# A change to a kernel

A Trainium2 kernel in raw Bass. Each change is traced through the code before it is run; then its result is given, and at the end why.

## The inputs

From the reference program:

~~~python
D_MODEL = 1024
BATCH = 1
SEQ = 256
DEPTH = 2
DEC_BATCH = 8
DEC_SEQ = 16
PAST_LEN = 512
CHUNK = 64
QBLK = 128
N_MIXERS = 2
N_MLA = (DEPTH + 1) // 2
N_RET = DEPTH // 2
MLA_HEADS = D_MODEL // 128
QK_NOPE = 128
QK_ROPE = 64
V_HEAD = 128
Q_LORA = 3 * D_MODEL // 8
KV_LORA = D_MODEL // 4
MLA_SCALE = (QK_NOPE + QK_ROPE) ** -0.5
RET_HEADS = 4
RET_DK = D_MODEL // RET_HEADS
RET_DV = 2 * D_MODEL // RET_HEADS
FFN_DIM = 256 * ((8 * D_MODEL // 3 + 255) // 256)
EPS = 1e-6
ROPE_THETA = 10000.0
kernel_name = 'mla_retention_macaron_stream_step'
_drawn_inputs = setup_inputs
def setup_inputs(seed: int = 0) -> dict:
    key = jax.random.key(seed)
    ks = iter(jax.random.split(key, 40))
    D, F = D_MODEL, FFN_DIM
    def nrm(shape, scale=1.0):
        return jax.random.normal(next(ks), shape, jnp.float32) * scale
    def gain(shape):
        return 1.0 + 0.01 * jax.random.normal(next(ks), shape, jnp.float32)
    return {
        'x_prompt': nrm((BATCH, SEQ, D)),
        'x_sample': nrm((DEC_BATCH, DEC_SEQ, D)),
        'cache_ckv': nrm((N_MLA, DEC_BATCH, PAST_LEN, KV_LORA)),
        'cache_kpe': nrm((N_MLA, DEC_BATCH, PAST_LEN, QK_ROPE)),
        'state_ret': nrm((N_RET, DEC_BATCH, RET_HEADS, RET_DK, RET_DV)),
        'norm_ffn1': gain((DEPTH, D)),
        'w_ffn1_gate': nrm((DEPTH, D, F), D ** -0.5),
        'w_ffn1_up': nrm((DEPTH, D, F), D ** -0.5),
        'w_ffn1_down': nrm((DEPTH, F, D), F ** -0.5),
        'norm_mix': gain((DEPTH, D)),
        'w_dq': nrm((N_MLA, D, Q_LORA), D ** -0.5),
        'q_norm': gain((N_MLA, Q_LORA)),
        'w_uq': nrm((N_MLA, Q_LORA, MLA_HEADS * (QK_NOPE + QK_ROPE)), Q_LORA ** -0.5),
        'w_dkv': nrm((N_MLA, D, KV_LORA + QK_ROPE), D ** -0.5),
        'kv_norm': gain((N_MLA, KV_LORA)),
        'w_uk': nrm((N_MLA, KV_LORA, MLA_HEADS, QK_NOPE), KV_LORA ** -0.5),
        'w_uv': nrm((N_MLA, KV_LORA, MLA_HEADS, V_HEAD), KV_LORA ** -0.5),
        'w_o_mla': nrm((N_MLA, MLA_HEADS * V_HEAD, D), (MLA_HEADS * V_HEAD) ** -0.5),
        'w_ret_in': nrm((N_RET, D, 2 * RET_HEADS * RET_DK + 2 * RET_HEADS * RET_DV), D ** -0.5),
        'ret_gn': gain((N_RET, RET_HEADS * RET_DV)),
        'w_ret_out': nrm((N_RET, RET_HEADS * RET_DV, D), (RET_HEADS * RET_DV) ** -0.5),
        'norm_ffn2': gain((DEPTH, D)),
        'w_ffn2_gate': nrm((DEPTH, D, F), D ** -0.5),
        'w_ffn2_up': nrm((DEPTH, D, F), D ** -0.5),
        'w_ffn2_down': nrm((DEPTH, F, D), F ** -0.5),
        'norm_final': gain((D,)),
    }
def setup_inputs(seed=0):
    import zlib
    import numpy as np
    out = dict(_drawn_inputs(seed))
    spreads = {}
    factors = {'norm_ffn1': 6.905,
     'norm_mix': 3.635,
     'q_norm': 8.0,
     'kv_norm': 5.83,
     'ret_gn': 64.0,
     'norm_ffn2': 21.911,
     'norm_final': 31.365}
    for name, (base, spread) in spreads.items():
        noise = np.random.default_rng([zlib.crc32(name.encode()), seed]).standard_normal(out[name].shape)
        drawn = base * np.exp(spread * noise) if base else spread * noise
        out[name] = jnp.asarray(drawn.astype(out[name].dtype))
    for name, factor in factors.items():
        out[name] = (out[name] * factor).astype(out[name].dtype)
    return out
~~~

## The kernel

This version passes the check below. Parts that the changes do not touch are left out, as marked.

~~~python
from contextlib import ExitStack
import concourse.bass as bass
import numpy as np
from concourse import mybir
from concourse.alu_op_type import AluOpType as ALU
F32 = mybir.dt.float32
F32R = mybir.dt.float32r
ACT = mybir.ActivationFunctionType
AX = mybir.AxisListType
P = 128
D_MODEL, SEQ, DEPTH, DEC_BATCH, DEC_SEQ, PAST_LEN = 1024, 256, 2, 8, 16, 512
CHUNK, QBLK = 64, 128
MLA_HEADS, NOPE, ROPE, Q_LORA, KV_LORA = D_MODEL // 128, 128, 64, 3 * D_MODEL // 8, D_MODEL // 4
MLA_SCALE = (NOPE + ROPE) ** -0.5
RET_HEADS = 4
RET_DK, RET_DV = D_MODEL // RET_HEADS, 2 * D_MODEL // RET_HEADS
# ... lines 17 to 19 left out
T = SEQ + DEC_BATCH * DEC_SEQ
TT = T // P
# ... lines 22 to 24 left out
KV = KV_LORA // P
# ... lines 26 to 37 left out
def stream_kernel(nc, a, out):
    ctx = ExitStack()
    with ctx:
        def sb(name, shape, dt=F32, where=ctx):
            return where.enter_context(nc.sbuf_tensor(name, shape, dt))
# ... lines 43 to 48 left out
        def sem(name):
            if name not in sems:
                sems[name] = ctx.enter_context(nc.semaphore(name))
            return sems[name]
        X = sb("X", [P, KD, T])
        XH = sb("XH", [P, KD, T], F32R)
        XL = sb("XL", [P, KD, T], F32R)
        RAW = sb("RAW", [P, 2, SLOT])
# ... lines 57 to 59 left out
        ident = sb("ident", [P, P])
# ... lines 61 to 65 left out
        bank = [ctx.enter_context(nc.psum_tensor(f"bank{i}", [P, 512], F32)) for i in range(8)]
        gate_ps, up_ps, down_ps, norm_ps, misc_ps = bank[0:2], bank[2:4], bank[4:6], bank[6], bank[7]
# ... lines 68 to 80 left out
        def load(sp, c, s, pieces):
            if not (isinstance(c, int) and c < 2):
                sp.wait_ge(lo_done, c - 1)
            for (lo, hi), src in pieces:
                dst = RAW[:, s, lo:hi].rearrange("p (k n) -> p k n", n=src.shape[2])
# ... lines 86 to 143 left out
        def gain_rows(name, li):
            src = a[name][li] if li is not None else a[name]
            return src.rearrange("(k p) -> k p", p=P)
        def start_sp(sp, ffn):
# ... lines 148 to 157 left out
            for name, li in GAINS[1:]:
                src = gain_rows(name, li)
# ... lines 160 to 208 left out
        class Ffn:
# ... lines 210 to 240 left out
            def pe(self, pe):
                def gate_pair(i, first):
                    for j in (0, 1):
                        s = (self.c0 + j) % 2
                        pe.wait_ge(lo_done, self.c0 + j + 2 * i + 1)
                        for part, ps in ((0, gate_ps[j]), (1, up_ps[j])):
                            if not first:
                                pe.wait_ge(self.act_done if part else self.scaled, 2 * i + (self.n0 + j - 1))
                            def w(W, k):
                                at = (part * KD + k) * P
# ... lines 251 to 282 left out
            def act(self, act):
                def gate_pair(i, widths):
                    for j in (0, 1):
# ... lines 286 to 290 left out
                        act.activation(tile(AH, n), au[:, j, :], ACT.Copy).then_inc(self.ah_done, 1)
# ... lines 292 to 316 left out
            def dve(self, dve):
                def gate_pair(i, widths):
                    for j in (0, 1):
# ... lines 320 to 323 left out
                        dve.tensor_tensor(gs[:, j, :], gate_ps[j][:, 0:T], rsb[:, 0:T], ALU.mult).then_inc(self.scaled, 1)
                        dve.wait_ge(self.silu_scaled, n + (self.n0 + 1))
                        dve.wait_ge(multiplied, c + 1)
                        dve.tensor_tensor(au[:, j, :], up_ps[j][:, 0:T], si[:, j, :], ALU.mult).then_inc(self.act_done, 1)
# ... lines 328 to 359 left out
            def pool(self, pool):
                pool.wait_ge(sem("rs"), self.s + 1)
                with pool.Fori(0, KF // 2) as i:
                    for j in (0, 1):
                        pool.wait_ge(self.silu_done, 2 * i + (self.n0 + j + 1))
                        pool.tensor_tensor(si[:, j, :], si[:, j, :], rsb[:, 0:T], ALU.mult).then_inc(self.silu_scaled, 1)
                norm_sums_pool(pool, self.s + 1)
        TOKEN_COLUMNS = slice(T, T + TT)
        def gain_y(act, m):
            act.wait_ge(sem(f"x_ready{N_NORMS - 1}"), m + 1)
            act.activation(gs[:, m % 2, :], X[:, m, :], ACT.Copy, scale=gain(FINAL_GAIN + m)).then_inc(sem("y_gained"), 1)
        def turn_y(pe, m, slot):
# ... lines 372 to 374 left out
            for t in range(TT):
                mm = pe.transpose(gate_ps[slot][:, t * P:(t + 1) * P], gs[:, slot, t * P:(t + 1) * P], ident[:, :])
            mm.then_inc(sem("y_turned"), 1)
        def take_y(act, m):
            act.wait_ge(sem("y_turned"), m + 1)
            act.activation(ytok[:, :, m * P:(m + 1) * P],
                           gate_ps[m % 2][:, 0:T].rearrange("p (t n) -> p t n", n=P), ACT.Copy).then_inc(sem("y_taken"), 1)
# ... lines 382 to 384 left out
        def end_act(act):
# ... lines 386 to 388 left out
            act.activation(ytok[:, 1, :], ytok[:, 1, :], ACT.Copy, scale=rsb[:, T + 1:T + 2]).then_inc(sem("y_done1"), 1)
        def end_dve(dve):
# ... lines 391 to 393 left out
            for t in (0, 2):
                dve.tensor_scalar(ytok[:, t, :], ytok[:, t, :], rsb[:, T + t:T + t + 1], None, ALU.mult).then_inc(sem("y_done0"), 1)
        def end_sp(sp):
            for t in range(TT):
                sp.wait_ge(sem(f"y_done{t % 2}"), t // 2 + 1)
                dst = out["y_prompt"][0, t * P:(t + 1) * P, :] if t < SEQ // P else \
                    out["y_sample"].rearrange("b s d -> (b s) d")
                sp.dma_start(dst, ytok[:, t, :]).then_inc(sem("stored"), 16)
        NP = SEQ // QBLK
        SC = NP * (NP + 1) // 2 * QBLK
        NC = PAST_LEN // P
# ... lines 405 to 423 stand in the diff
                cqh = sb("cqh", [P, KQ, T], F32R, r1)
                cql = sb("cql", [P, KQ, T], F32R, r1)
                ckv = sb("ckv", [P, KV, T], F32, r1)
                pe_raw = sb("pe_raw", [P, T], F32, r1)
                pe_cos = sb("pe_cos", [P, T], F32, r1)
                pe_sin = sb("pe_sin", [P, T], F32, r1)
                rq = sb("rq", [P, T], F32, r1)
                rkv = sb("rkv", [P, T], F32, r1)
                acc_q = sb("acc_q", [P, T], F32, r1)
                acc_kv = sb("acc_kv", [P, T], F32, r1)
            with ExitStack() as r2:
# ... lines 435 to 449 stand in the diff
            def __init__(self, s, c0, next_widths):
                self.s, self.c0 = s, c0
                self.widths = [SLOT] * 3 + [KQ * UQ] * 4 + [SLOT] * (KD // 2) + list(next_widths)
            def look_act(self, act, q):
                c = self.c0 + q + 2
# ... lines 455 to 459 left out
            def sp(self, sp):
# ... lines 461 to 474 left out
                sp.dma_start(wuk[:, :, :], a["w_uk"][0].rearrange("(k p) h n -> p k (h n)", p=P)).then_inc(sem("wuk_in"), 16)
# ... lines 476 to 480 left out
            def sp_attention(self, sp):
                sp.wait_ge(multiplied, self.c0 + 7)
                sp.wait_ge(sem("m_rope"), 3 + 3 * 4)
                for b in range(DEC_BATCH):
                    if b == NCB:
                        for t in range(TT):
                            sp.wait_ge(sem("m_tok"), t + 1)
                            for o, n, lo, hi in (("ckv", KV_LORA, 0, KV_LORA), ("kpe", ROPE, KV_LORA, LR)):
                                if t < SEQ // P:
                                    dst = out[f"new_{o}_prompt"][0, 0, t * P:(t + 1) * P, :]
                                else:
                                    dst = out[f"new_{o}_sample"][0].rearrange("b s d -> (b s) d")
                                sp.dma_start(dst, tok[:, t, lo:hi]).then_inc(sem("stored"), 16)
                    if b >= NCB:
                        sp.wait_ge(sem("m_olat"), b - NCB + 1)
                    sp.dma_start(cc[:, b % NCB, :, :],
                                 a["cache_ckv"][0, b].rearrange("(p k) d -> p k d", k=NC)).then_inc(sem(f"cc_in{b % NCB}"), 16)
                    sp.dma_start(cp[:, b % NCB, :, :],
                                 a["cache_kpe"][0, b].rearrange("(p k) d -> p k d", k=NC)).then_inc(sem(f"cc_in{b % NCB}"), 16)
            def pe(self, pe):
# ... lines 501 to 519 left out
                def q_sum():
                    pe.wait_ge(sem("m_acc_q"), KQ)
                    pe.matmul(norm_ps[:, 0:T], ones[:, :], acc_q[:, :], start=True, stop=True).then_inc(sem("m_ssq"), 1)
                pe.wait_ge(sem("m_proj"), 2)
                projection(2, KD, XH, XL, two, False, q_sum)
                def rotate(n):
# ... lines 526 to 530 left out
                    pe.matmul(misc_ps[:, 0:T], rot, pe_raw[:, :], start=True, stop=True).then_inc(sem("m_turned"), 1)
                for g in range(4):
                    q, s = 3 + g, (c0 + 3 + g) % 2
                    pe.wait_ge(lo_done, c0 + q + 1)
                    for part in range(3):
# ... lines 536 to 542 left out
                        if part == 1 and g == 0:
                            pe.wait_ge(sem("m_acc_kv"), KV)
                            pe.wait_ge(sem("m_var_q"), 1)
                            pe.matmul(norm_ps[:, 0:T], ones[:, :], acc_kv[:, :], start=True, stop=True).then_inc(sem("m_sskv"), 1)
# ... lines 547 to 554 left out
                for g in range(KD // 2):
# ... lines 556 to 560 left out
                    for part, ps in enumerate((gate_ps[g % 2], up_ps[g % 2])):
                        def w(W, k):
                            return two(W[:, s, :], part, k)
                        for k in range(KD):
                            if g == 0 and part == 0:
                                pe.wait_ge(sem("m_ol"), MLA_HEADS + k // 4 + 1)
# ... lines 567 to 574 left out
            def pe_prompt(self, pe):
                pe.wait_ge(sem("wuk_in"), 16)
# ... lines 577 to 585 left out
                pe.wait_ge(sem("m_ckvT"), KV)
                pe.wait_ge(sem("m_rope"), 3)
# ... lines 588 to 595 left out
                for t in range(TT):
# ... lines 597 to 604 left out
                    pe.transpose(ps[:, KV_LORA:KV_LORA + P], kpT[:, t * P:(t + 1) * P], ident[:, :]).then_inc(sem("m_tok_turned"), 1)
# ... lines 606 to 614 left out
                def scores(h):
                    pe.wait_ge(sem("m_kn"), h + 1)
                    if h == 0:
                        pe.wait_ge(sem("m_rope"), 3 + 3 * 4)
                    if h >= 2:
                        pe.wait_ge(sem("m_exp"), 2 * (h - 1))
                    ps = up_ps[h % 2]
                    at = 0
                    for blk in range(NP):
                        n, q0 = (blk + 1) * QBLK, blk * QBLK
                        pe.matmul(ps[:, at:at + n], qn[:, h, q0:q0 + QBLK], kn[:, h % 2, 0:n], start=True, stop=False)
                        mm = pe.matmul(ps[:, at:at + n], qp[:, h, q0:q0 + QBLK], kpT[:, 0:n], start=False, stop=True)
                        at += n
                    mm.then_inc(sem("m_scores"), 1)
                def turn(h):
                    pe.wait_ge(sem("m_pr"), 2 * (h + 1))
                    if h < 2:
                        pe.wait_ge(sem("m_tok"), TT)
                    if h >= 2:
                        pe.wait_ge(sem("m_prT"), h - 1)
                    for i in range(SC // P):
                        mm = pe.transpose(down_ps[h % 2][:, i * P:(i + 1) * P], pr[:, h % 2, i * P:(i + 1) * P], ident[:, :])
                    mm.then_inc(sem("m_prTurned"), 1)
                def mix(h):
                    ps = (norm_ps, misc_ps)[h % 2]
                    pe.wait_ge(sem("m_prT"), h + 1)
                    if h < 2:
                        pe.wait_ge(sem("m_val_out"), 4)
                    if h >= 2:
                        pe.wait_ge(sem("m_ol"), h - 1)
                    at = 0
                    for blk in range(NP):
                        for k in range(blk + 1):
                            mm = pe.matmul(ps[:, blk * QBLK:(blk + 1) * QBLK], val[:, k, h * P:(h + 1) * P],
                                           prT[:, h % 2, at:at + P], start=(k == 0), stop=(k == blk))
                            at += P
                    mm.then_inc(sem("m_mixed"), 1)
                def sample_queries(i):
# ... lines 653 to 737 stand in the diff
                        h = 4 * i + e
                        for t in range(KV):
                            mm = pe.matmul(ps[:, e * P:(e + 1) * P], wuv[:, t, h * P:(h + 1) * P], lat[:, t, :, h, :],
                                           start=(t == 0), stop=(t == KV - 1))
                    mm.then_inc(sem("m_vout"), 1)
            def act(self, act):
                for q in range(3):
# ... lines 745 to 748 left out
                    for t in ((0, 1), (2,), ())[q]:
                        act.wait_ge(sem("m_proj"), t + 1)
                        act.activation(cqh[:, t, :], cq[:, t, :], ACT.Copy, scale=gain(Q_GAIN + t)).then_inc(sem("m_cqh"), 1)
# ... lines 752 to 756 left out
                for i, ps in enumerate((gate_ps[0], gate_ps[1], up_ps[0], up_ps[1])):
                    act.wait_ge(sem("m_wukT"), i + 1)
                    act.activation(wukT[:, 2 * i:2 * i + 2, :].rearrange("p h n -> p (h n)"), ps[:, :], ACT.Copy).then_inc(sem("m_wukT_out"), 1)
                act.wait_ge(sem("m_rope"), 3 + 3 * 4)
                for i, ps in enumerate((down_ps[0], down_ps[1], norm_ps, misc_ps)):
                    act.wait_ge(sem("m_val"), i + 1)
                    act.activation(val[:, i // 2, (i % 2) * 512:(i % 2 + 1) * 512], ps[:, :], ACT.Copy).then_inc(sem("m_val_out"), 1)
                for t in range(TT):
                    act.wait_ge(sem("m_tok_turned"), t + 1)
                    act.activation(tok[:, t, :], down_ps[t % 2][:, 0:LR], ACT.Copy).then_inc(sem("m_tok"), 1)
                def sample_queries(i):
                    act.wait_ge(sem("m_qlat"), i + 1)
                    ps = (gate_ps[0], gate_ps[1], up_ps[0], up_ps[1])[i]
                    for t in range(KV):
# ... lines 771 to 780 stand in the diff
                            act.wait_ge(sem("m_scores"), i - 1)
                        act.activation(kn[:, i % 2, :], gate_ps[i % 2][:, 0:SEQ], ACT.Copy).then_inc(sem("m_kn"), 1)
                    h = i - 3
# ... lines 784 to 789 stand in the diff
                        if h >= 2:
                            act.wait_ge(sem("m_mixed"), h - 1)
                        act.activation(prT[:, h % 2, :], down_ps[h % 2][:, 0:SC], ACT.Copy).then_inc(sem("m_prT"), 1)
                    h = i - 1
                    if 0 <= h < MLA_HEADS:
                        act.wait_ge(sem("m_negmax"), h + 1)
                        if h >= 2:
                            act.wait_ge(sem("m_prTurned"), h - 1)
                        at = 0
                        for blk in range(NP):
                            n = (blk + 1) * QBLK
                            act.activation(pr[:, h % 2, at:at + n], up_ps[h % 2][:, at:at + n], ACT.Exp,
# ... lines 802 to 832 stand in the diff
                                   ACT.Copy).then_inc(sem("m_oh"), 1)
                for q in range(7, 6 + KD // 2):
                    self.look_act(act, q)
                act.wait_ge(sem("stored"), 16 * 2 * TT)
                act.wait_ge(multiplied, self.c0 + self.N_CHUNKS)
# ... lines 838 to 841 left out
            def dve(self, dve):
# ... lines 843 to 845 left out
                def root(ss, name, n):
                    dve.wait_ge(sem(ss), 1)
                    dve.tensor_scalar(var[:, 0:T], norm_ps[:, 0:T], 1.0 / n, EPS, ALU.mult, ALU.add).then_inc(sem(name), 1)
                    dve.wait_ge(sem(name), 1)
                    dve.reciprocal(var[:, 0:T], var[:, 0:T]).then_inc(sem(name), 1)
                for q in range(3):
                    for part in range(2):
# ... lines 853 to 856 left out
                        dve.tensor_tensor(targets[t], (gate_ps, up_ps)[part][q % 2][:, 0:T], rsb[:, 0:T], ALU.mult)\
                           .then_inc(sem("m_proj"), 1)
                    self.look_dve(dve, q)
                    for t in ((0, 1), (2,), ())[q]:
                        dve.wait_ge(sem("m_cqh"), t + 1)
                        dve.scalar_tensor_tensor(cql[:, t, :], cq[:, t, :], gain(Q_GAIN + t), cqh[:, t, :].bitcast(F32),
                                                 ALU.mult, ALU.subtract).then_inc(sem("m_cql"), 1)
                def turned_by_sin(n):
# ... lines 865 to 867 left out
                        dve.wait_ge(sem("m_rope"), 3 * n)
                    dve.wait_ge(sem("m_turned"), n + 1)
                    dve.tensor_tensor(pe_sin[:, :], misc_ps[:, 0:T], msin, ALU.mult).then_inc(sem("m_turn_read"), 1)
                turned_by_sin(0)
                dve.wait_ge(sem("m_rq"), 1)
                for g in range(4):
                    q = 3 + g
                    for part in range(3):
                        dve.wait_ge(*((multiplied, c0 + q + 1) if part == 2 else (sem("m_part0"), 3 + 2 * g + part + 1)))
                        if part == 2:
                            dve.wait_ge(sem("m_rope"), 3 * g + 1)
                        dst = qn[:, 2 * g + part, :] if part < 2 else pe_raw[:, :]
                        dve.tensor_tensor(dst, (gate_ps, up_ps, down_ps)[part][q % 2][:, 0:T], rq[:, :], ALU.mult)\
# ... lines 881 to 885 left out
                    turned_by_sin(g + 1)
                    if g >= 2:
                        self.look_dve(dve, q)
                    if g == 1:
                        dve.wait_ge(sem("m_rkv"), 1)
# ... lines 891 to 898 stand in the diff
                                          ALU.subtract).then_inc(sem("m_ol"), 1)
                    h = i - 1
                    if 0 <= h < MLA_HEADS:
                        dve.wait_ge(sem("m_scores"), h + 1)
                        at = 0
                        for blk in range(NP):
                            n = (blk + 1) * QBLK
                            dve.tensor_reduce(stat[:, h % 2, blk:blk + 1], up_ps[h % 2][:, at:at + n], AX.X, ALU.max)\
                               .then_inc(sem("m_max"), 1)
                            at += n
                        dve.wait_ge(sem("m_max"), 2 * (h + 1))
                        dve.tensor_scalar(stat[:, h % 2, 2:4], stat[:, h % 2, 0:2], -MLA_SCALE, None, ALU.mult)\
                           .then_inc(sem("m_negmax"), 1)
                        dve.wait_ge(sem("m_exp"), 2 * (h + 1))
                        dve.reciprocal(stat[:, h % 2, 6:8], stat[:, h % 2, 4:6]).then_inc(sem("m_inv"), 1)
                        dve.wait_ge(sem("m_inv"), h + 1)
                        at = 0
                        for blk in range(NP):
                            n = (blk + 1) * QBLK
# ... lines 918 to 952 stand in the diff
                                      XH[:, 4 * i:4 * i + 4, SEQ:T].bitcast(F32), ALU.subtract).then_inc(sem("m_ol"), 1)
                for g in range(KD // 2):
                    for part in range(2):
                        m = 2 * g + part
                        dve.wait_ge(*((multiplied, c0 + 7 + g + 1) if part else (sem("m_o_part0"), g + 1)))
                        dve.tensor_tensor(X[:, m, :], X[:, m, :], (gate_ps, up_ps)[part][g % 2][:, 0:T], ALU.add)\
# ... lines 959 to 961 left out
                dve.wait_ge(sem("stored"), 16 * 2 * TT)
# ... lines 963 to 966 left out
            def pool(self, pool):
                pool.wait_ge(multiplied, self.c0)
                pool.wait_ge(sem("acc"), KD * (self.s + 1))
                pool.memset(qp[ROPE:P, :, :], 0.0).then_inc(sem("m_mask"), 1)
                pool.memset(kpT[ROPE:P, :], 0.0).then_inc(sem("m_mask"), 1)
                for blk in range(NP):
                    row, q0 = MASK_ROW[blk], blk * QBLK
                    pool.wait_ge(sem("m_mask"), 2 + 2 * blk)
                    pool.memset(qp[row:row + 1, :, q0:q0 + CHUNK], 1.0).then_inc(sem("m_mask"), 1)
                    pool.wait_ge(sem("m_mask"), 3 + 2 * blk)
                    pool.memset(kpT[row:row + 1, q0 + CHUNK:q0 + QBLK], -1e30).then_inc(sem("m_mask"), 1)
                pool.wait_ge(sem("m_mask"), 2 + 2 * NP)
                for name, src, n, total, ready in (("q", cq, KQ, acc_q, 0), ("kv", ckv, KV, acc_kv, KQ)):
                    for t in range(n):
# ... lines 981 to 983 left out
                        dst = sq[:, 0, :] if t else total[:, :]
                        pool.tensor_tensor(dst, src[:, t, :], src[:, t, :], ALU.mult)\
                            .then_inc(sem(f"m_sq_{name}" if t else f"m_acc_{name}"), 1)
                        if t:
                            pool.wait_ge(sem(f"m_sq_{name}"), t)
                            pool.tensor_tensor(total[:, :], total[:, :], sq[:, 0, :], ALU.add).then_inc(sem(f"m_acc_{name}"), 1)
                for n in range(5):
                    outs = [(0, qp[0:ROPE, 2 * n - 2, :]), (ROPE, qp[0:ROPE, 2 * n - 1, :])] if n else [(ROPE, kpT[0:ROPE, :])]
# ... lines 992 to 994 left out
                        pool.wait_ge(sem("m_rope"), 3 * n)
                    pool.wait_ge(sem("m_proj"), 6 + 3 * n)
                    pool.tensor_tensor(pe_cos[:, :], pe_raw[:, :], mcos, ALU.mult).then_inc(sem("m_rope"), 1)
                    pool.wait_ge(sem("m_rope"), 3 * n + 1)
                    pool.wait_ge(sem("m_turn_read"), n + 1)
                    for lo, dst in outs:
# ... lines 1001 to 1014 stand in the diff
        PAIR = 2 * DEC_SEQ
        PAIRS = DEC_BATCH // 2
        N_NEW = D * (DEC_BATCH + 1)
        HC = 4 * P + P + 8
        DECAY, XI, ZETA = slice(0, 4 * P), slice(4 * P, 5 * P), 5 * P
        G16 = ZETA + 4
        with ExitStack() as r:
# ... lines 1022 to 1028 left out
            vh = sb("vh", [P, TT, HV], F32R, r)
            vl = sb("vl", [P, TT, HV], F32R, r)
# ... lines 1031 to 1035 left out
            qz = sb("qz", [P, D, DEC_BATCH * PAIR], F32, r)
            st = sb("st", [P, DEC_BATCH, D, HV], F32, r)
            nsp = sb("nsp", [P, D, HV], F32, r)
            on = sb("on", [P, TT, HV], F32, r)
# ... lines 1040 to 1043 left out
        class Retention:
# ... lines 1045 to 1066 left out
            def sp(self, sp):
# ... lines 1068 to 1084 left out
                def load_states(h, of):
                    for b in of:
                        sp.dma_start(st[:, b, :, :], head_of(a["state_ret"][0, b], h)).then_inc(self.st_in[b % 2], 16)
                def store_states(h, group):
                    for b in self.ORDER[3 * group:3 * group + 3]:
                        sp.wait_ge(sem("r_ns"), N_NEW * h + (2 * PAIRS * (b % 2) + PAIRS + b // 2 + 1))
                        sp.dma_start(head_of(out["new_state_sample"][0, b], h), st[:, b, :, :]).then_inc(self.stored[group], 16)
# ... lines 1092 to 1145 left out
            def pe_head(self, pe, h):
# ... lines 1147 to 1168 left out
                for t, ps in enumerate(self.TURNED_K):
                    for d in range(D):
                        at = (t % 2 * D + d) * P
# ... lines 1172 to 1188 left out
                pe.wait_ge(sem("r_vl"), TT * h + TT)
# ... lines 1190 to 1199 left out
                def new_states(part):
# ... lines 1201 to 1205 left out
                    if part == 0:
                        pe.wait_ge(sem("r_kl"), 4 * h + 4)
                        pe.wait_ge(sem("r_on"), TT * h + 1)
# ... lines 1209 to 1224 left out
                def turn(e):
                    for t in range(TT):
                        mm = pe.transpose(self.TURNED_O[e][:, t * P:(t + 1) * P], on[:, t, e * P:(e + 1) * P], ident[:, :])
                    mm.then_inc(sem("r_o_turned"), 1)
# ... lines 1229 to 1485 left out
def constants():
# ... lines 1487 to 1492 left out
    turn, half = np.zeros((P, P), f), ROPE // 2
# ... lines 1494 to 1500 left out
    scale = RET_DK ** -0.5
# ... lines 1502 to 1504 left out
    for g in lg:
        prompt = np.where(i >= p, np.exp(g * np.maximum(i - p, 0)), 0.0) * scale
        mine = (p // DEC_SEQ == j // DEC_SEQ) & (j % DEC_SEQ >= s)
        sample = np.where(mine, np.exp(g * np.maximum(j % DEC_SEQ - s, 0)), 0.0) * scale
# ... lines 1509 to 1536 left out
~~~

## The check

Each version is built for the chip and then run in the instruction-level simulator with its race detector on. The run must end, and the outputs must be finite and agree with the reference within bounds. A version can fail by a data race, a semaphore race, a deadlock, NaN or inf, wrong values, a read of memory that it has not written, or a refusal by the build. The simulator fills memory that was never written with NaN and refuses most reads of bytes that still belong to an earlier tile. The race detector takes semaphore waits and drains, with what follows from them, as order. Queue order serves between TensorE's matmuls and transposes, except in the row-tile case below; on another engine it does not order a compute instruction's write after an earlier compute instruction's read, whatever the distance. It also counts as data races, when nothing orders them, two engines on one PSUM bank and 32-partition quadrant, reads included; two matmuls from different row tiles of one tiling mode into one bank and quadrant; and two Pool instructions in which different Q7 cores both read or both write the same 16 partitions, the cores being counted from each operand's start partition. A wait on an engine's compute instruction covers its earlier compute instructions. Most reads of SBUF or PSUM bytes last written under another tensor's name are refused, padding included.

## Change 1, to the kernel above

~~~diff
--- before.py
+++ after.py
@@ -405,19 +405,26 @@
         HQ = MLA_HEADS * DEC_SEQ
         PAST, NEW = slice(0, PAST_LEN), slice(PAST_LEN, PAST_LEN + P)
         LR = KV_LORA + ROPE
+        HP = PAST_LEN // 2
+        KW = HP + DEC_SEQ
+        CACHE_ORDER = tuple(range(0, NC, 2)) + tuple(range(1, NC, 2))
         MASK_ROW = (ROPE, ROPE + 32)
         with ExitStack() as r:
             mtab = sb("mtab", [P, P + 2 * T], F32, r)
             rot, mcos, msin = mtab[:, 0:P], mtab[:, P:P + T], mtab[:, P + T:P + 2 * T]
-            qn = sb("qn", [P, MLA_HEADS, T], F32, r)
+            with ExitStack() as ru:
+                qn = sb("qn", [P, MLA_HEADS, T], F32, ru)
+                wuk = sb("wuk", [P, KV, D_MODEL], F32, ru)
+            with ExitStack() as ru:
+                kt = sb("kt", [P, 2, KV + 1, 2 * KW], F32, ru)
+                ps_ = sb("ps_", [P, 2, PAST_LEN + P], F32, ru)
             qp = sb("qp", [P, MLA_HEADS, T], F32, r)
-            ckvT = sb("ckvT", [P, KV, T], F32, r)
-            kpT = sb("kpT", [P, T], F32, r)
+            kall = sb("kall", [P, KV + 1, T], F32, r)
+            ckvT, kpT = kall[:, 0:KV, :], kall[:, KV, :]
             tok = sb("tok", [P, TT, LR], F32, r)
-            wuk = sb("wuk", [P, KV, D_MODEL], F32, r)
             wuv = sb("wuv", [P, KV, D_MODEL], F32, r)
             wukT = sb("wukT", [P, MLA_HEADS, KV_LORA], F32, r)
-            qps = sb("qps", [ROPE, DEC_BATCH, MLA_HEADS, DEC_SEQ], F32, r)
+            qps = sb("qps", [P, 2, DEC_BATCH, MLA_HEADS, DEC_SEQ], F32, r)
             lat = sb("lat", [P, KV, DEC_BATCH, MLA_HEADS, DEC_SEQ], F32, r)
             with ExitStack() as r1:
                 cq = sb("cq", [P, KQ, T], F32, r1)
@@ -435,15 +442,13 @@
                 NCB = 4
                 cc = sb("cc", [P, NCB, NC, KV_LORA], F32, r2)
                 cp = sb("cp", [P, NCB, NC, ROPE], F32, r2)
-                stat = sb("stat", [P, 2, 8], F32, r2)
+                stat = sb("stat", [P, 2, 10], F32, r2)
                 with ExitStack() as r3:
                     val = sb("val", [P, NP, D_MODEL], F32, r3)
                     kn = sb("kn", [P, 2, SEQ], F32, r3)
                     pr = sb("pr", [P, 2, SC], F32, r3)
                     prT = sb("prT", [P, 2, SC], F32, r3)
                 with ExitStack() as r3:
-                    kt = sb("kt", [P, 2, KV + 1, PAST_LEN], F32, r3)
-                    ps_ = sb("ps_", [P, 2, PAST_LEN + P], F32, r3)
                     psT = sb("psT", [P, 2, PAST_LEN + P], F32, r3)
         class Mla:
             N_CHUNKS = 7 + KD // 2
@@ -653,85 +658,102 @@
                     ps = (gate_ps[0], gate_ps[1], up_ps[0], up_ps[1])[i]
                     if i == 0:
                         pe.wait_ge(sem("m_kn"), MLA_HEADS)
-                    if i == 2:
-                        pe.wait_ge(sem("m_exp"), 2 * MLA_HEADS)
+                    if i >= 2:
+                        pe.wait_ge(sem("m_exp"), 2 * (MLA_HEADS - 3 + i))
                     for t in range(KV):
                         for e in range(2):
                             h = 2 * i + e
                             mm = pe.matmul(ps[:, (t * 2 + e) * P:(t * 2 + e + 1) * P], wukT[:, h, t * P:(t + 1) * P],
                                            qn[:, h, SEQ:T], start=True, stop=True)
                     mm.then_inc(sem("m_qlat"), 1)
-                for i in range(MLA_HEADS + 3):
+                for i in range(MLA_HEADS + 2):
                     if i < MLA_HEADS:
                         keys(i)
-                    elif i > MLA_HEADS:
-                        sample_queries(2 * (i - MLA_HEADS - 1))
-                        sample_queries(2 * (i - MLA_HEADS - 1) + 1)
+                    if i == MLA_HEADS:
+                        sample_queries(0)
+                        sample_queries(1)
                     if 0 <= i - 3:
                         mix(i - 3)
                     if 0 <= i - 1 < MLA_HEADS:
                         scores(i - 1)
+                    if i == MLA_HEADS + 1:
+                        sample_queries(2)
                     if 0 <= i - 2 < MLA_HEADS:
                         turn(i - 2)
+                sample_queries(3)
+                self.pe_turn_cache(pe, 0)
+                mix(MLA_HEADS - 1)
+            SA, SB = (up_ps[1], down_ps[1]), (down_ps[0], norm_ps)
+            def pe_turn_cache(self, pe, b):
+                pe.wait_ge(sem(f"cc_in{b % NCB}"), 32 * (b // NCB + 1))
+                for t, ps in enumerate(gate_ps):
+                    if b == 0:
+                        pe.wait_ge(sem("m_lat"), KV * (t + 1))
+                    else:
+                        pe.wait_ge(sem("m_kt_act"), 2 * b - 1 + t)
+                    for i, k in enumerate(CACHE_ORDER):
+                        mm = pe.transpose(ps[:, i * P:(i + 1) * P], cc[:, b % NCB, k, t * P:(t + 1) * P], ident[:, :])
+                    mm.then_inc(sem("m_cturned"), 1)
+                if b == 0:
+                    pe.wait_ge(sem("m_lat"), 3 * KV)
+                else:
+                    pe.wait_ge(sem("m_kt_dve"), b)
+                if b >= 2:
+                    pe.wait_ge(sem("m_psT"), 2 * b - 3)
+                for k in range(NC // 2):
+                    pair = cp[:, b % NCB, 2 * k:2 * k + 2, :].rearrange("p k d -> p (k d)")
+                    mm = pe.transpose(up_ps[0][:, k * P:(k + 1) * P], pair, ident[:, :])
+                mm.then_inc(sem("m_cturned"), 1)
             def pe_sample(self, pe):
-                def turn_cache(b):
-                    pe.wait_ge(sem(f"cc_in{b % NCB}"), 32 * (b // NCB + 1))
-                    if b == 0:
-                        pe.wait_ge(sem("m_lat"), 4 * KV)
-                    if b >= 1:
-                        pe.wait_ge(sem("m_kt_act"), 2 * b)
-                        pe.wait_ge(sem("m_kt_dve"), b)
-                    for t, ps in enumerate((gate_ps[0], gate_ps[1], up_ps[0])):
-                        for k in range(NC):
-                            if t < KV:
-                                mm = pe.transpose(ps[:, k * P:(k + 1) * P], cc[:, b % NCB, k, t * P:(t + 1) * P], ident[:, :])
-                            else:
-                                mm = pe.transpose(ps[0:ROPE, k * P:(k + 1) * P], cp[:, b % NCB, k, :], ident[:, :])
-                        mm.then_inc(sem("m_cturned"), 1)
                 def scores(b):
                     pe.wait_ge(sem("m_kt_act"), 2 * (b + 1))
                     pe.wait_ge(sem("m_kt_dve"), b + 1)
+                    pe.wait_ge(sem("m_kt_new"), b + 1)
                     if b == 0:
-                        pe.wait_ge(sem("m_qps"), 1)
-                        pe.wait_ge(sem("m_prT"), MLA_HEADS)
-                    if b >= 1:
-                        pe.wait_ge(sem("m_sexp"), 2 * b)
-                    new = slice(SEQ + b * DEC_SEQ, SEQ + (b + 1) * DEC_SEQ)
-                    for ps, n, ks in ((up_ps[1], PAST_LEN, [kt[:, b % 2, 0, :], kt[:, b % 2, 1, :], kt[0:ROPE, b % 2, 2, :]]),
-                                      (down_ps[0], DEC_SEQ, [ckvT[:, 0, new], ckvT[:, 1, new], kpT[0:ROPE, new]])):
-                        qs = [x.rearrange("p h q -> p (h q)") for x in (lat[:, 0, b, :, :], lat[:, 1, b, :, :], qps[:, b, :, :])]
-                        for i in range(3):
-                            mm = pe.matmul(ps[:, 0:n], qs[i], ks[i], start=(i == 0), stop=(i == 2))
+                        pe.wait_ge(sem("m_qps"), 3)
+                        pe.wait_ge(sem("m_lat"), 4 * KV)
+                    if b == 1:
+                        pe.wait_ge(sem("m_ol"), MLA_HEADS - 1)
+                    if b >= 2:
+                        pe.wait_ge(sem("m_sexp"), 3 * (b - 1))
+                    qs = [x.rearrange("p h q -> p (h q)") for x in (lat[:, 0, b, :, :], lat[:, 1, b, :, :],
+                                                                    qps[:, 0, b, :, :], qps[:, 1, b, :, :])]
+                    for i, t in ((0, 0), (1, 1), (2, KV)):
+                        mm = pe.matmul(self.SA[b % 2][:, 0:KW], qs[i], kt[:, b % 2, t, 0:KW], start=(i == 0), stop=(i == 2))
+                    mm.then_inc(sem("m_sscores"), 1)
+                    for i, t in ((0, 0), (1, 1), (3, KV)):
+                        past = kt[:, b % 2, t, KW:KW + HP] if t < KV else kt[:, b % 2, t, 0:HP]
+                        mm = pe.matmul(self.SB[b % 2][:, 0:HP], qs[i], past, start=(i == 0), stop=(i == 3))
                     mm.then_inc(sem("m_sscores"), 1)
                 def turn(b):
                     pe.wait_ge(sem("m_ps"), b + 1)
                     if b == 0:
                         pe.wait_ge(sem("m_ol"), MLA_HEADS)
-                    if b >= 1:
-                        pe.wait_ge(sem("m_psT"), 2 * b)
-                    for k in range(NC + 1):
-                        ps = down_ps[1][:, k * P:(k + 1) * P] if k < NC else norm_ps[:, 0:P]
-                        mm = pe.transpose(ps, ps_[:, b % 2, k * P:(k + 1) * P], ident[:, :])
+                    else:
+                        pe.wait_ge(sem("m_olat"), b)
+                    pe.wait_ge(sem("m_kt_dve"), min(b + 2, DEC_BATCH))
+                    pe.transpose(up_ps[0][:, HP:HP + P], ps_[:, b % 2, NEW], ident[:, :]).then_inc(sem("m_psTurned"), 1)
+                    for k in range(NC):
+                        mm = pe.transpose(misc_ps[:, k * P:(k + 1) * P], ps_[:, b % 2, k * P:(k + 1) * P], ident[:, :])
                     mm.then_inc(sem("m_psTurned"), 1)
                 def mix(b):
                     pe.wait_ge(sem("m_psT"), 2 * (b + 1))
-                    if b >= 1:
-                        pe.wait_ge(sem("m_olat"), b)
                     for t in range(KV):
                         for k in range(NC + 1):
-                            lhs = cc[:, b % NCB, k, t * P:(t + 1) * P] if k < NC else tok[:, TT - 1, t * P:(t + 1) * P]
+                            lhs = cc[:, b % NCB, CACHE_ORDER[k], t * P:(t + 1) * P] if k < NC else tok[:, TT - 1, t * P:(t + 1) * P]
                             mm = pe.matmul(misc_ps[:, t * P:(t + 1) * P], lhs, psT[:, b % 2, k * P:(k + 1) * P],
                                            start=(k == 0), stop=(k == NC))
                     mm.then_inc(sem("m_smixed"), 1)
-                for i in range(DEC_BATCH + 2):
-                    if i >= 2:
-                        turn(i - 2)
-                    if 0 <= i - 1 < DEC_BATCH:
-                        scores(i - 1)
-                    if i < DEC_BATCH:
-                        turn_cache(i)
-                    if i >= 2:
-                        mix(i - 2)
+                self.pe_turn_cache(pe, 1)
+                scores(0)
+                for b in range(1, DEC_BATCH):
+                    scores(b)
+                    turn(b - 1)
+                    if b + 1 < DEC_BATCH:
+                        self.pe_turn_cache(pe, b + 1)
+                    mix(b - 1)
+                turn(DEC_BATCH - 1)
+                mix(DEC_BATCH - 1)
                 pe.wait_ge(sem("m_olat"), DEC_BATCH)
                 for i, ps in enumerate(down_ps):
                     for e in range(4):
@@ -771,10 +793,17 @@
                         act.activation(lat[:, t, :, 2 * i:2 * i + 2, :].rearrange("p b e q -> p e b q"),
                                        ps[:, t * 2 * P:(t + 1) * 2 * P].rearrange("p (e b q) -> p e b q", e=2, b=DEC_BATCH),
                                        ACT.Copy).then_inc(sem("m_lat"), 1)
+                def turned_cache(b):
+                    for t in range(KV):
+                        act.wait_ge(sem("m_cturned"), 3 * b + t + 1)
+                        if b >= 2:
+                            act.wait_ge(sem("m_sscores"), 2 * (b - 1))
+                        act.activation(kt[:, b % 2, t, :].rearrange("p (c n) -> p c n", c=2)[:, :, 0:HP],
+                                       gate_ps[t][:, :].rearrange("p (c n) -> p c n", c=2), ACT.Copy).then_inc(sem("m_kt_act"), 1)
                 for i in range(MLA_HEADS + 3):
                     if i == MLA_HEADS + 2:
-                        for j in range(4):
-                            sample_queries(j)
+                        sample_queries(3)
+                        turned_cache(0)
                     if i < MLA_HEADS:
                         act.wait_ge(sem("m_keys"), i + 1)
                         if i >= 2:
@@ -784,6 +813,9 @@
                     if h >= 0:
                         act.wait_ge(sem("m_mixed"), h + 1)
                         act.activation(XH[:, h, 0:SEQ], (norm_ps, misc_ps)[h % 2][:, 0:SEQ], ACT.Copy).then_inc(sem("m_oh"), 1)
+                    if i == MLA_HEADS + 1:
+                        for j in range(3):
+                            sample_queries(j)
                     h = i - 2
                     if 0 <= h < MLA_HEADS:
                         act.wait_ge(sem("m_prTurned"), h + 1)
@@ -802,31 +834,28 @@
                                            bias=stat[:, h % 2, 2 + blk:3 + blk], scale=MLA_SCALE,
                                            accum_out=stat[:, h % 2, 4 + blk:5 + blk]).then_inc(sem("m_exp"), 1)
                             at += n
-                for i in range(DEC_BATCH + 2):
-                    b = i - 2
-                    if 0 <= b < DEC_BATCH:
-                        act.wait_ge(sem("m_psTurned"), b + 1)
-                        if b >= 2:
-                            act.wait_ge(sem("m_smixed"), b - 1)
-                        act.activation(psT[:, b % 2, PAST], down_ps[1][:, :], ACT.Copy).then_inc(sem("m_psT"), 1)
-                        act.activation(psT[:, b % 2, NEW], norm_ps[:, 0:P], ACT.Copy).then_inc(sem("m_psT"), 1)
-                    b = i - 1
-                    if 0 <= b < DEC_BATCH:
-                        act.wait_ge(sem("m_snegmax"), b + 1)
-                        act.wait_ge(sem("m_zero"), b + 1)
-                        act.activation(ps_[:, b % 2, PAST], up_ps[1][:, :], ACT.Exp, bias=stat[:, b % 2, 2:3], scale=MLA_SCALE,
-                                       accum_out=stat[:, b % 2, 4:5]).then_inc(sem("m_sexp"), 1)
-                        at = PAST_LEN + b * DEC_SEQ
-                        act.activation(ps_[:, b % 2, at:at + DEC_SEQ], down_ps[0][:, 0:DEC_SEQ], ACT.Exp,
-                                       bias=stat[:, b % 2, 2:3], scale=MLA_SCALE,
-                                       accum_out=stat[:, b % 2, 5:6]).then_inc(sem("m_sexp"), 1)
-                    b = i
-                    if b < DEC_BATCH:
-                        for t in range(KV):
-                            act.wait_ge(sem("m_cturned"), 3 * b + t + 1)
-                            if b >= 2:
-                                act.wait_ge(sem("m_sscores"), b - 1)
-                            act.activation(kt[:, b % 2, t, :], gate_ps[t][:, :], ACT.Copy).then_inc(sem("m_kt_act"), 1)
+                turned_cache(1)
+                def turned_probs(b):
+                    act.wait_ge(sem("m_psTurned"), 2 * b + 1)
+                    if b >= 2:
+                        act.wait_ge(sem("m_smixed"), b - 1)
+                    act.activation(psT[:, b % 2, NEW], up_ps[0][:, HP:HP + P], ACT.Copy).then_inc(sem("m_psT"), 1)
+                    act.wait_ge(sem("m_psTurned"), 2 * b + 2)
+                    act.activation(psT[:, b % 2, PAST], misc_ps[:, :], ACT.Copy).then_inc(sem("m_psT"), 1)
+                for b in range(DEC_BATCH):
+                    if b >= 1:
+                        turned_probs(b - 1)
+                        if b + 1 < DEC_BATCH:
+                            turned_cache(b + 1)
+                    act.wait_ge(sem("m_snegmax"), b + 1)
+                    act.wait_ge(sem("m_zero"), b + 1)
+                    sa, sb_ = self.SA[b % 2], self.SB[b % 2]
+                    new = PAST_LEN + b * DEC_SEQ
+                    for j, (dst, src) in enumerate(((slice(0, HP), sa[:, 0:HP]), (slice(HP, PAST_LEN), sb_[:, 0:HP]),
+                                                    (slice(new, new + DEC_SEQ), sa[:, HP:KW]))):
+                        act.activation(ps_[:, b % 2, dst], src, ACT.Exp, bias=stat[:, b % 2, 2:3], scale=MLA_SCALE,
+                                       accum_out=stat[:, b % 2, 4 + j:5 + j]).then_inc(sem("m_sexp"), 1)
+                turned_probs(DEC_BATCH - 1)
                 for i in range(2):
                     act.wait_ge(sem("m_vout"), i + 1)
                     act.activation(XH[:, 4 * i:4 * i + 4, SEQ:T], down_ps[i][:, :].rearrange("p (h n) -> p h n", h=4),
@@ -891,8 +920,20 @@
                         for t in range(KV):
                             dve.scalar_tensor_tensor(ckvT[:, t, :], ckv[:, t, :], gain(KV_GAIN + t), rkv[:, :],
                                                      ALU.mult, ALU.mult).then_inc(sem("m_ckvT"), 1)
+                def turned_cache(b):
+                    dve.wait_ge(sem("m_cturned"), 3 * b + 3)
+                    if b >= 2:
+                        dve.wait_ge(sem("m_sscores"), 2 * (b - 1))
+                    dve.tensor_copy(kt[:, b % 2, KV, 0:HP], up_ps[0][:, 0:HP]).then_inc(sem("m_kt_dve"), 1)
+                def mixed(b):
+                    dve.wait_ge(sem("m_smixed"), b + 1)
+                    dve.tensor_copy(lat[:, :, b, :, :].rearrange("p t h q -> p t (h q)"),
+                                    misc_ps[:, 0:KV * P].rearrange("p (t n) -> p t n", t=KV))\
+                       .then_inc(sem("m_olat"), 1)
                 for i in range(MLA_HEADS + 3):
                     h = i - 3
+                    if i == MLA_HEADS + 2:
+                        turned_cache(0)
                     if h >= 0:
                         dve.wait_ge(sem("m_oh"), h + 1)
                         dve.tensor_tensor(XL[:, h, 0:SEQ], (norm_ps, misc_ps)[h % 2][:, 0:SEQ], XH[:, h, 0:SEQ].bitcast(F32),
@@ -918,35 +959,27 @@
                             dve.tensor_scalar(pr[:, h % 2, at:at + n], pr[:, h % 2, at:at + n], stat[:, h % 2, 6 + blk:7 + blk],
                                               None, ALU.mult).then_inc(sem("m_pr"), 1)
                             at += n
-                for i in range(DEC_BATCH + 2):
-                    b = i - 1
-                    if 0 <= b < DEC_BATCH:
-                        st = stat[:, b % 2, :]
-                        dve.wait_ge(sem("m_sscores"), b + 1)
-                        dve.tensor_reduce(st[:, 0:1], up_ps[1][:, :], AX.X, ALU.max).then_inc(sem("m_smax"), 1)
-                        dve.tensor_reduce(st[:, 1:2], down_ps[0][:, 0:DEC_SEQ], AX.X, ALU.max).then_inc(sem("m_smax"), 1)
-                        dve.wait_ge(sem("m_smax"), 3 * b + 2)
-                        dve.tensor_tensor(st[:, 3:4], st[:, 0:1], st[:, 1:2], ALU.max).then_inc(sem("m_smax"), 1)
-                        dve.wait_ge(sem("m_smax"), 3 * b + 3)
-                        dve.tensor_scalar(st[:, 2:3], st[:, 3:4], -MLA_SCALE, None, ALU.mult).then_inc(sem("m_snegmax"), 1)
-                        dve.wait_ge(sem("m_sexp"), 2 * (b + 1))
-                        dve.tensor_tensor(st[:, 6:7], st[:, 4:5], st[:, 5:6], ALU.add).then_inc(sem("m_sinv"), 1)
-                        dve.wait_ge(sem("m_sinv"), 2 * b + 1)
-                        dve.reciprocal(st[:, 7:8], st[:, 6:7]).then_inc(sem("m_sinv"), 1)
-                        dve.wait_ge(sem("m_sinv"), 2 * b + 2)
-                        dve.tensor_scalar(ps_[:, b % 2, :], ps_[:, b % 2, :], st[:, 7:8], None, ALU.mult).then_inc(sem("m_ps"), 1)
-                    b = i
-                    if b < DEC_BATCH:
-                        dve.wait_ge(sem("m_cturned"), 3 * b + 3)
-                        if b >= 2:
-                            dve.wait_ge(sem("m_sscores"), b - 1)
-                        dve.tensor_copy(kt[0:ROPE, b % 2, KV, :], up_ps[0][0:ROPE, :]).then_inc(sem("m_kt_dve"), 1)
-                    b = i - 2
-                    if b >= 0:
-                        dve.wait_ge(sem("m_smixed"), b + 1)
-                        dve.tensor_copy(lat[:, :, b, :, :].rearrange("p t h q -> p t (h q)"),
-                                        misc_ps[:, 0:KV * P].rearrange("p (t n) -> p t n", t=KV))\
-                           .then_inc(sem("m_olat"), 1)
+                turned_cache(1)
+                for b in range(DEC_BATCH):
+                    st = stat[:, b % 2, :]
+                    for j, (ps, n) in enumerate(((self.SA[b % 2], KW), (self.SB[b % 2], HP))):
+                        dve.wait_ge(sem("m_sscores"), 2 * b + 1 + j)
+                        dve.tensor_reduce(st[:, j:j + 1], ps[:, 0:n], AX.X, ALU.max).then_inc(sem("m_smax"), 1)
+                    dve.wait_ge(sem("m_smax"), 3 * b + 2)
+                    dve.tensor_tensor(st[:, 3:4], st[:, 0:1], st[:, 1:2], ALU.max).then_inc(sem("m_smax"), 1)
+                    dve.wait_ge(sem("m_smax"), 3 * b + 3)
+                    dve.tensor_scalar(st[:, 2:3], st[:, 3:4], -MLA_SCALE, None, ALU.mult).then_inc(sem("m_snegmax"), 1)
+                    if 2 <= b + 1 < DEC_BATCH:
+                        turned_cache(b + 1)
+                    dve.wait_ge(sem("m_sexp"), 3 * (b + 1))
+                    dve.tensor_reduce(st[:, 7:8], st[:, 4:7], AX.X, ALU.add).then_inc(sem("m_sinv"), 1)
+                    dve.wait_ge(sem("m_sinv"), 2 * b + 1)
+                    dve.reciprocal(st[:, 8:9], st[:, 7:8]).then_inc(sem("m_sinv"), 1)
+                    dve.wait_ge(sem("m_sinv"), 2 * b + 2)
+                    dve.tensor_scalar(ps_[:, b % 2, :], ps_[:, b % 2, :], st[:, 8:9], None, ALU.mult).then_inc(sem("m_ps"), 1)
+                    if b >= 1:
+                        mixed(b - 1)
+                mixed(DEC_BATCH - 1)
                 for i in range(2):
                     dve.wait_ge(sem("m_oh"), MLA_HEADS + i + 1)
                     dve.tensor_tensor(XL[:, 4 * i:4 * i + 4, SEQ:T], down_ps[i][:, :].rearrange("p (h n) -> p h n", h=4),
@@ -1001,14 +1034,21 @@
                         pool.tensor_tensor(dst, pe_cos[lo:lo + ROPE, :], pe_sin[lo:lo + ROPE, :], ALU.add)\
                             .then_inc(sem("m_rope"), 1 if len(outs) == 2 else 2)
                 pool.wait_ge(sem("m_rope"), 3 + 3 * 4)
-                pool.tensor_copy(qps[:, :, :, :], qp[0:ROPE, :, SEQ:T].rearrange("p h (b q) -> p b h q", b=DEC_BATCH))\
-                    .then_inc(sem("m_qps"), 1)
+                sample = qp[:, :, SEQ:T].rearrange("p h (b q) -> p b h q", b=DEC_BATCH)
+                pool.memset(qps[0:ROPE, 1, :, :, :], 0.0).then_inc(sem("m_qps"), 1)
+                pool.tensor_copy(qps[:, 0, :, :, :], sample).then_inc(sem("m_qps"), 1)
+                pool.tensor_copy(qps[ROPE:P, 1, :, :, :], sample[0:ROPE]).then_inc(sem("m_qps"), 1)
                 for b in range(DEC_BATCH):
                     if b == 0:
-                        pool.wait_ge(sem("m_prT"), MLA_HEADS)
-                        pool.wait_ge(sem("m_ol"), MLA_HEADS)
+                        pool.wait_ge(sem("m_qlat"), 4)
+                    else:
+                        pool.wait_ge(sem("m_zero"), b)
                     if b >= 2:
-                        pool.wait_ge(sem("m_psTurned"), b - 1)
+                        pool.wait_ge(sem("m_sscores"), 2 * (b - 1))
+                    new = slice(SEQ + b * DEC_SEQ, SEQ + (b + 1) * DEC_SEQ)
+                    pool.tensor_copy(kt[:, b % 2, :, HP:KW], kall[:, :, new]).then_inc(sem("m_kt_new"), 1)
+                    if b >= 2:
+                        pool.wait_ge(sem("m_psTurned"), 2 * (b - 1))
                     pool.memset(ps_[:, b % 2, NEW], 0.0).then_inc(sem("m_zero"), 1)
                 norm_sums_pool(pool, self.s + 1)
         HV, E, D = RET_DV, RET_DV // P, RET_DK // P
~~~

### Trace

1. Hunks in order.
 - Allocation: `qn`, `wuk` move to a nested stack `ru`; `kt`, `ps_` take a second `ru`; `kall` replaces `ckvT`/`kpT`; `qps` doubles; `stat` grows to 10 columns.
 - PE prompt: `sample_queries` is spread over the head loop, and `pe_turn_cache(0)` is added.
 - PE sample: scores are split over banks `SA`/`SB`, probabilities turn into `up_ps[0]` and `misc_ps`, with semaphores `m_kt_new`, `m_sscores` (2 per b), `m_sexp` (3) and `m_psTurned` (2).
 - ACT: `turned_cache`, `turned_probs`, three Exps per b.
 - DVE: `turned_cache`, `mixed`, reductions over `st[:, 4:7]`.
 - Pool: three `qps` writes, and a `kt` copy per b.

2. Sizes of the union, per partition. `qn` is 8·384·4 = 12288 B and `wuk` is 2·1024·4 = 8192 B, together 20480 B. `kt` is 2·3·544·4 = 13056 B and `ps_` is 2·640·4 = 5120 B, together 18176 B. The second pair fits over the first.

3. Do `qn` and `kt` hand over in order? ACT writes `kt` after `m_cturned`, whose transposes follow `sample_queries(3)` on PE. Pool waits for `m_qlat` 4. A wait on a PE instruction covers the earlier ones, so the last `qn` and `wuk` readers are behind both. That pair is sound taken alone.

4. Where do the next tensors land? `qp = sb("qp", ..., r)` stands after both `with ExitStack() as ru:` blocks have closed. `sb` is `where.enter_context(nc.sbuf_tensor(...))`, and leaving such a context deallocates the tensor. The unions in the kernel before (`r1` then `r2`, `r3` then `r3`) depend on exactly that release, and each stands at the end of its enclosing stack. Here the union is closed first and the permanent tensors come after it. No placeholder tensor in `r` holds the 20480 bytes.

5. Offsets from the base of `r`, after `mtab` (call that 0), with released space used again:
 - `qn` 0–12288, `wuk` 12288–20480, `kt` 0–13056, `ps_` 13056–18176.
 - `qp`, 12288 B, takes 0–12288, exactly over `qn`.
 - `kall`, 3·384·4 = 4608 B, takes 12288–16896, over `wuk`. Its third plane `kpT` is 15360–16896.
 - `tok`, 3840 B, takes 16896–20736, also mostly over `wuk`.
 Could lines 43 to 48 alter this? They are left out, but `sb` itself is printed whole, and its `return` comes before them.

6. Are these pairs alive together? `qn` is written by DVE in the four groups (`dst = qn[:, 2 * g + part, :]`) and read by prompt `scores`, which in the same head reads `qp[:, h, ...]` and `kpT`. `wuk` is read in `pe_prompt` next to `ckvT`. So both halves of each pair are needed at once.

7. Is the write into `wuk` ordered with the writes into `kall`? The DMA `sp.dma_start(wuk[:, :, :], ...)` increments `wuk_in`. The only printed wait on it is `pe.wait_ge(sem("wuk_in"), 16)` at the head of `pe_prompt`. Pool runs `pool.memset(kpT[ROPE:P, :], 0.0)` after waiting only for `multiplied` at c0 and `acc`. DVE writes `ckvT[:, t, :]` after `m_rkv`, which comes from the kv sum of squares. Neither path holds a wait on `wuk_in`. The lines before the DMA on SP (461 to 474) are left out; they could delay the DMA behind some event, but an order from the DMA to Pool or DVE needs a wait from which its completion follows. The Trainium skill's DMA page says that only the full completion count of a DMA shows that its data has landed. Thus the DMA's bytes at 12288–16896 and the Pool and DVE writes there meet with no order shown.

8. What would follow if they were let by? For g = 0 DVE writes `qn` heads 0 and 1 over all 128 partitions. Pool then waits `m_proj` 6 + 3 = 9 and writes `qp[0:ROPE, 0, :]` and `qp[0:ROPE, 1, :]` over the lower half. When `scores(0)` reads `qn[:, 0, 0:128]`, partitions 0–63 were last written as `qp`, and the `qp` read finds its mask rows 64–127 last written as `qn`. Those reads would be refused. They come later than the writes of step 7: `scores(0)` waits for `m_rope` 15.

9. Remaining places, banks first. For b = 0 SA is `up_ps[1]` and SB is `down_ps[0]`; for b = 1, `down_ps[1]` and `norm_ps`. `scores(0)` waits `m_lat` 8, so ACT has emptied `up_ps[1]`. `down_ps[0]` last served `turn(6)`, which ACT emptied into `prT` before those `m_lat` copies. `scores(1)` waits `m_ol` 7, which covers head 6's reads of `norm_ps`. For b ≥ 2 `m_sexp` 3(b−1) covers the Exps of b−2, and DVE's reductions precede `m_snegmax`, which those Exps awaited.

10. `up_ps[0]` holds rope keys in columns 0–255 and the turned NEW block in 256–383. `turn(b)` waits `m_kt_dve` min(b+2, 8), so DVE's read is over. `pe_turn_cache(b)` waits `m_psT` 2b−3, the NEW copy of b−2: for b = 2 that is 1. With PE's order turn(0), cache(2), this is the first ACT increment of `turned_probs(0)`, which needs only `m_psTurned` 1. No cycle arises there.

11. New values: `CACHE_ORDER` is (0, 2, 1, 3). Transposing `cp` pairs puts even chunks in rows 0–63 and odd ones in 64–127. `qps[:, 0]` carries the queries over rows 0–63 with zero and mask rows of `qp` above. For even chunks the upper rows of `kt` hold odd keys, so the rows above must be zero, the masks at 64 and 96 too. The masks are set to 1.0 only in `q0:q0 + CHUNK` with q0 at 0 and 128, while the sample slice starts at 256, so they are zero. `qps[:, 1]` has zeros below and queries above. This part is consistent.

12. Operands: ACT and DVE read PSUM, Pool only SBUF, and every `kt` column read is written beforehand (0–255, 256–271 by Pool, 272–527). The SBUF sum shrinks by about 2 KiB through the smaller `r3`, and `tok` and the rest only move down.

13. Weighing. The released union under `qp`, `kall` and `tok` is the decisive fault. The first conflict met is the `wuk` DMA against the `kpT` memset and the `ckvT` writes, with no wait between them; refused reads of `qn`, `qp` or `wuk` would be next. The forecast is a data race, with a refused stale read as the nearest alternative.

Verdict before the run: it fails with a data race (chance of passing: 10 in 100).

### Result

The version failed with a data race.

~~~text
RaceCondition: Single-core race (core 0)
WRITE(wuk) without proper synchronization with prior op WRITE(kall) which is Pool instruction #66, but this WRITE is only synchronized with Pool instructions through #61. The current op is SDMA packets on HWDGE queue of SP (qSPDynamicHW) engines 0,1,2,3,4,5,6,7,8,9,10,11,12,13,14,15 (#108 on engine 0).
Prior Instruction I-820 :  PL TensorTensor out=[dt.float32@kall_set+768:[[1152, 64], [1, 384]]] in=[dt.float32@pe_cos_set+24576:[[384, 64], [1, 384]], dt.float32@pe_sin_set+24576:[[384, 64], [1, 384]]] op=AluOpType.add  update:S[m_rope]+=2
Current Instruction I-158 :  SP DMACopy out=[dt.float32@wuk_set:[[2048, 128], [1024, 2], [1, 1024]]] in=[dt.float32@w_uk_dram_set:[[1024, 128], [131072, 2], [1, 1024]]] queue=qSPDynamicHW mode=Copy oob_is_err=True cce_op=AluOpType.bypass single_packet=False ant_dge_precooked=True  update:S[wuk_in]+=16
~~~

## Trying a fix

Steps 4, 5 and 7 found it: `kall_set+768` is plane `kpT` over released `wuk` bytes. Pool #66 is the rope add, not step 7's memset. A holder in `r` must keep the union. Separately, the last `qps` copy shifts Q7 cores without waits.

~~~diff
--- before.py
+++ after.py
@@ -419,4 +419,5 @@
                 kt = sb("kt", [P, 2, KV + 1, 2 * KW], F32, ru)
                 ps_ = sb("ps_", [P, 2, PAST_LEN + P], F32, ru)
+            ru_hold = sb("ru_hold", [P, MLA_HEADS * T + KV * D_MODEL], F32, r)
             qp = sb("qp", [P, MLA_HEADS, T], F32, r)
             kall = sb("kall", [P, KV + 1, T], F32, r)
@@ -1038,5 +1039,7 @@
                 pool.memset(qps[0:ROPE, 1, :, :, :], 0.0).then_inc(sem("m_qps"), 1)
                 pool.tensor_copy(qps[:, 0, :, :, :], sample).then_inc(sem("m_qps"), 1)
+                pool.wait_ge(sem("m_qps"), 2)
                 pool.tensor_copy(qps[ROPE:P, 1, :, :, :], sample[0:ROPE]).then_inc(sem("m_qps"), 1)
+                pool.wait_ge(sem("m_qps"), 3)
                 for b in range(DEC_BATCH):
                     if b == 0:
~~~

`ru_hold` takes 3072 + 2048 floats, 20480 B, so `qp`, `kall` and `tok` start past both unions. The total stays about 2 KiB under the old layout. The `m_qps` waits count only earlier Pool writes, so they cannot deadlock, and they order cores 0–3 against cores 4–7 on partitions 64–127. The remaining risk is a left-out wait that relied on old addresses, or a later fault that the early stop hid. Chance of passing: 83 in 100.

The patched version passed the check.

The run confirms that a holder in `r`, kept through `qp`, `kall` and `tok`, removes the overlap while `kt` and `ps_` still share bytes with `qn` and `wuk`. It cures the fault. The patched version was not run on a chip. The two `m_qps` waits were not tested alone, so no run shows whether the check would have failed without them; they give up overlap between Pool's cores around the last `qps` copy. No other printed place needs mending.

## Why change 1 failed

Leaving a stack frees its tensors, and whatever is allocated next may take their bytes. The rule comes from the message and the check: writes that overlap, from a DMA and an engine, need an order between them, and here the space is free too early.

In the kernel before the change, `wuk`, `ckvT` and `kpT` were separate tensors, all held in `r`, so their writes needed no order. A chip would be harmed as well: `wuk` and `kpT` are both needed, and either order of the writes destroys data.

The trace in hindsight. Step 4, the release before `qp`, decided it; steps 5 and 7 gave the pair `wuk` and `kall`.

Steps 7 and 13 are false in naming the `kpT` memset: the message has the load ordered through Pool #61, and the memsets precede that. In the reported pair the load comes second.

Step 12 is false in "shrinks by about 2 KiB through the smaller `r3`". The smaller `r3` saves 22528 − 16384 = 6144 bytes, `qps` adds 4096 and `stat` 16, a net 2032. In the failing version the released `qn` and `wuk` free 20480 more; the holder takes these back.

Step 7 left SP lines 461 to 474 open; the message settles that they give no order after #66. The refused reads of step 8 were not run; the patched version removes that overlap.

The trace did not weigh the Pool cores. The copy into `qps[ROPE:P, 1, ...]` writes partitions 64 to 127 with cores 0 to 3, where the copy before it and the later `kt` copy use cores 4 to 7. The check's text counts that as a race without waits, but no run showed it.

To carry over. When a change makes two allocations share space through scoped stacks, check what is allocated after the scopes close. Unless something holds the space, a later tensor may take the released bytes, and that is wrong when it is in use together with the tensors of the closed scopes.
